# A change to a kernel

A Trainium2 kernel in Tile. Each change is traced through the code before it is run; then its result is given, and at the end why.

## The inputs

From the reference program:

~~~python
D_MODEL = 2048
BATCH = 1
SEQ = 256
DEPTH = 2
N_MIXERS = 2
N_CONV_LAYERS = (DEPTH + 1) // 2
N_RWKV_LAYERS = DEPTH // 2
CONV_WIDTH = 3
HEAD_SIZE = 64
N_HEADS = D_MODEL // HEAD_SIZE
D_DECAY_LORA = 96
D_AAA_LORA = 96
D_GATE_LORA = 256
D_FF = 5632
RMS_EPS = 1e-6
GN_EPS = 64e-5
L2_EPS = 1e-12
kernel_name = "hybrid_shortconv_rwkv7_convffn"
_first_inputs = setup_inputs
_narrow_inputs = setup_inputs
~~~

The reference program's inputs, by name, type and shape:

~~~text
x: float32 [1, 256, 2048]
norm_g: float32 [2, 4, 2048]
sc_w_in: float32 [1, 2048, 6144]
sc_conv: float32 [1, 3, 2048]
sc_w_out: float32 [1, 2048, 2048]
rw_mu: float32 [1, 6, 2048]
rw_wr: float32 [1, 2048, 2048]
rw_wk: float32 [1, 2048, 2048]
rw_wv: float32 [1, 2048, 2048]
rw_wo: float32 [1, 2048, 2048]
rw_w0: float32 [1, 2048]
rw_w1: float32 [1, 2048, 96]
rw_w2: float32 [1, 96, 2048]
rw_a0: float32 [1, 2048]
rw_a1: float32 [1, 2048, 96]
rw_a2: float32 [1, 96, 2048]
rw_g1: float32 [1, 2048, 256]
rw_g2: float32 [1, 256, 2048]
rw_kk: float32 [1, 2048]
rw_ka: float32 [1, 2048]
rw_rk: float32 [1, 32, 64]
rw_gn_g: float32 [1, 2048]
rw_gn_b: float32 [1, 2048]
ffn_w_up: float32 [2, 2048, 11264]
ffn_conv: float32 [2, 3, 11264]
ffn_conv_b: float32 [2, 11264]
ffn_w_down: float32 [2, 5632, 2048]
~~~

## The kernel

This version passes the check below. Parts that the changes do not touch are left out, as marked.

~~~python
from contextlib import ExitStack
from types import SimpleNamespace
import numpy as np
import concourse.bass as bass
import concourse.tile as tile
from concourse import mybir
from concourse._compat import with_exitstack
F32 = mybir.dt.float32
F32R = mybir.dt.float32r
F16 = mybir.dt.float16
AF = mybir.ActivationFunctionType
ALU = mybir.AluOpType
AX = mybir.AxisListType
PSUM = bass.MemoryType.PSUM
DRAM = bass.MemoryType.DRAM
P = 128
T = 256
NB = T // P
GC = 256
CH = 64
NCH = T // CH
HS = 64
RMS_EPS = 1e-6
GN_EPS = 64e-5
EM05 = 0.6065306597126334
LEVELS = (2, 4, 8, 16, 32)
NRES = 1024.0
C_ID = 0
C_MA = C_ID + P
C_MB = C_MA + P
C_LV = C_MB + P
C_M1 = C_LV + 64 * len(LEVELS)
C_I = C_M1 + 64
C_IND = C_I + 64
C_RST = C_IND + 2
C_N = C_RST + 2 * T
def constants():
    c = np.zeros((P, C_N), np.float32)
    c[:, C_ID:C_ID + P] = np.eye(P)
    r = np.arange(P)[:, None] % 64
    t = np.arange(64)[None, :]
    strict, incl = r < t, r <= t
    c[:, C_MA:C_MA + P] = np.concatenate([strict, incl], 1)
    c[:, C_MB:C_MB + P] = np.concatenate([incl, strict], 1)
    for i, m in enumerate(LEVELS):
        c[:, C_LV + 64 * i:C_LV + 64 * (i + 1)] = (r // (2 * m) == t // (2 * m)) & (r % (2 * m) >= m) & (t % (2 * m) < m)
# ... lines 47 to 49 left out
    c[64:, C_IND + 1] = 1
    c[:, C_RST:] = (np.arange(2 * T) % CH != 0)[None]
    return c
def vec_layout(D, FF):
    KT = D // P
    off, pos = {}, 0
    for name, n in [("sc", 3 * KT), ("mu", 6 * KT), ("w0", KT), ("a0", KT), ("kk", KT), ("ka", KT), ("rk", KT),
                    ("fc0", 3 * 2 * FF // P), ("fb0", 2 * FF // P), ("fc1", 3 * 2 * FF // P), ("fb1", 2 * FF // P)]:
        off[name] = pos
        pos += n
    return off, pos
@with_exitstack
def trunk(ctx: ExitStack, tc: tile.TileContext, x, ng, vec, cst, gnp, win, wout, up0, dn0, wl1, wv, wr, wk, wl2, wo,
          up1, dn1, out):
    nc = tc.nc
    D = x.shape[1]
    FF = dn0.shape[0] * P
    KT = D // P
    NG = D // GC
    NC5 = D // 512
    PAIRS = D // P
    VO, NV = vec_layout(D, FF)
    RAWW = min(2048, KT * GC)
    cpool = ctx.enter_context(tc.tile_pool(name="cpool", bufs=1))
    wraw = ctx.enter_context(tc.tile_pool(name="wraw", bufs=2))
    wspl = ctx.enter_context(tc.tile_pool(name="wspl", bufs=4))
    dram = ctx.enter_context(tc.tile_pool(name="dram", bufs=1, space=DRAM))
    vecs = cpool.tile([P, NV], F32, name="vecs")
    csts = cpool.tile([P, C_N], F32, name="csts")
    ident = csts[:, C_ID:C_ID + P]
    nhalf = cpool.tile([P, 8], F32, name="nhalf")
    nc.gpsimd.memset(nhalf, -0.5)
    def vcol(name, i):
        return vecs[:, VO[name] + i:VO[name] + i + 1]
    def load_w(src, pw):
        n = src.shape[-1]
        raw = wraw.tile([P, RAWW], F32, name="raw")
        nc.sync.dma_start(raw[:, :n], src)
        res = []
        for i in range(n // pw):
            hl = wspl.tile([P, 2, 1024], F32R, name="hl")
            s = raw[:, i * pw:(i + 1) * pw]
            nc.scalar.activation(hl[:, 0, :pw], s, AF.Copy)
            nc.vector.tensor_tensor(out=hl[:, 1, :pw], in0=s, in1=hl[:, 0, :pw].bitcast(F32), op=ALU.subtract)
            res.append(hl)
        return res
    def mm3(o, wh, wl, xh, xl, start, stop):
        nc.tensor.matmul(o, wh, xh, start=start, stop=False)
        nc.tensor.matmul(o, wh, xl, start=False, stop=False)
        nc.tensor.matmul(o, wl, xh, start=False, stop=stop)
    def split(hl_h, hl_l, src):
        nc.scalar.activation(hl_h, src, AF.Copy)
        nc.vector.tensor_tensor(out=hl_l, in0=src, in1=hl_h.bitcast(F32), op=ALU.subtract)
    def group_a(src, xs, ps):
        kt = 0
        for r in range(src.shape[-1] // RAWW):
            for hl in load_w(src[:, r * RAWW:(r + 1) * RAWW], 1024):
                for i in range(4):
                    for j in range(2):
                        c = i * GC + j * P
                        xh, xl = xs(kt, j)
                        mm3(ps[:, j, :T], hl[:, 0, c:c + P], hl[:, 1, c:c + P], xh, xl, kt == 0, kt == KT - 1)
                    kt += 1
    def proj_b(rows, get2, ppool, hpool):
        ps = [[ppool.tile([P, 512], F32, name="b") for _ in range(NC5)] for _ in range(NB)]
        nk = rows.shape[0]
        pw = min(1024, D)
        a = None
        for kt in range(nk):
            if kt % 2 == 0:
                src = get2(kt)
                a = hpool.tile([P, 2, 2, T], F32R, name="ahl")
                split(a[:, 0], a[:, 1], src)
            for pi, hl in enumerate(load_w(rows[kt], pw)):
                for blk in range(NB):
                    ah = a[:, 0, kt % 2, blk * P:(blk + 1) * P]
                    al = a[:, 1, kt % 2, blk * P:(blk + 1) * P]
                    for q in range(pw // 512):
                        o = ps[blk][pi * (pw // 512) + q]
                        mm3(o, ah, al, hl[:, 0, q * 512:(q + 1) * 512], hl[:, 1, q * 512:(q + 1) * 512],
                            kt == 0, kt == nk - 1)
        return ps
    def load_g(pool, i):
        g = pool.tile([P, D], F32, name="gb", bufs=2)
        nc.scalar.dma_start(g, ng[i:i + 1, :].partition_broadcast(P))
        return g
    def rstd(pool, acc):
        s = pool.tile([P, 1], F32, name="s")
        nc.vector.tensor_reduce(out=s, in_=acc, axis=AX.X, op=ALU.add)
        nc.vector.tensor_scalar(out=s, in0=s, scalar1=1.0, scalar2=RMS_EPS, op0=ALU.mult, op1=ALU.add)
        r = pool.tile([P, 1], F32, name="r")
        nc.gpsimd.tensor_tensor(out=r, in0=s, in1=nhalf[:, 0:1], op=ALU.pow)
        return r
    isd = float(D) ** -0.5
    def post(pool, ps, g, xres, blk):
        acc = pool.tile([P, NC5], F32, name="acc")
        us = []
        for n in range(NC5):
            sl = slice(n * 512, (n + 1) * 512)
            j = pool.tile([P, 512], F32, name="junk")
            nc.scalar.activation(j, ps[n], AF.Square, scale=isd, accum_out=acc[:, n:n + 1])
            u = pool.tile([P, 512], F32, name="u", bufs=2 * NC5)
            nc.vector.tensor_tensor(out=u, in0=ps[n], in1=g[:, sl], op=ALU.mult)
# ... lines 153 to 157 left out
    def pre(pool, ppool, g, xres, blk, evac):
        acc = pool.tile([P, NC5], F32, name="acc")
        for n in range(NC5):
            j = pool.tile([P, 512], F32, name="junk")
            nc.scalar.activation(j, xres[:, n * 512:(n + 1) * 512], AF.Square, scale=isd, accum_out=acc[:, n:n + 1])
        r = rstd(pool, acc)
        for n in range(NC5):
            sl = slice(n * 512, (n + 1) * 512)
            xn = pool.tile([P, 512], F32, name="xn")
            nc.vector.scalar_tensor_tensor(xn, xres[:, sl], r, g[:, sl], ALU.mult, ALU.mult)
            pt = ppool.tile([P, 4, P], F32, name="b")
            for i in range(4):
                nc.tensor.transpose(pt[:, i, :], xn[:, i * P:(i + 1) * P], ident)
            evac(pt, n * 4, blk)
    def evac_hl(xhl):
        def f(pt, kt0, blk):
            h = xhl[:, kt0:kt0 + 4, 0, blk * P:(blk + 1) * P]
            split(h, xhl[:, kt0:kt0 + 4, 1, blk * P:(blk + 1) * P], pt)
        return f
    def conv3(dst, ps, w, bias):
        if bias is None:
            nc.scalar.activation(dst, ps, AF.Identity, scale=w[2])
        else:
            nc.scalar.activation(dst, ps, AF.Identity, scale=w[2], bias=bias)
        nc.vector.scalar_tensor_tensor(dst[:, 1:], ps[:, :T - 1], w[1], dst[:, 1:], ALU.mult, ALU.add)
        nc.vector.scalar_tensor_tensor(dst[:, 2:], ps[:, :T - 2], w[0], dst[:, 2:], ALU.mult, ALU.add)
    def xsel(xhl):
        return lambda kt, j: (xhl[:, kt, 0, :], xhl[:, kt, 1, :])
    def conv_mixer(xhl, z, ppool, pool):
        for g in range(NG):
            cs = pool.tile([P, 2, T], F32, name="cs")
            hv = pool.tile([P, 2, T], F32, name="hv")
            y = pool.tile([P, 2, T], F32, name="y")
            for which in range(3):
                ps = ppool.tile([P, 2, 512], F32, name="a")
                group_a(win[3 * g + which], xsel(xhl), ps)
                if which == 0:
                    nc.scalar.activation(cs, ps[:, :, :T], AF.Copy)
                elif which == 1:
                    nc.vector.tensor_tensor(out=hv, in0=ps[:, :, :T], in1=cs, op=ALU.mult)
                    for j in range(2):
                        f = 2 * g + j
                        conv3(y[:, j], hv[:, j], [vcol("sc", t * KT + f) for t in range(3)], None)
                else:
                    nc.vector.tensor_tensor(out=z[:, 2 * g:2 * g + 2, :], in0=ps[:, :, :T], in1=y, op=ALU.mult)
    def ffn_up(xhl, ups, hid, fc, fb, ppool, pool):
        NF = FF // P
        for g in range(FF // GC):
            gate = pool.tile([P, 2, T], F32, name="gate")
            upv = pool.tile([P, 2, T], F32, name="upv")
            for which, dst in ((0, gate), (1, upv)):
                ps = ppool.tile([P, 2, 512], F32, name="a")
                group_a(ups[2 * g + which], xsel(xhl), ps)
                for j in range(2):
                    f = which * NF + 2 * g + j
                    conv3(dst[:, j], ps[:, j, :T], [vcol(fc, t * 2 * NF + f) for t in range(3)], vcol(fb, f))
                if which == 0:
                    nc.scalar.activation(gate, gate, AF.Silu)
            nc.vector.tensor_tensor(out=hid[:, 2 * g:2 * g + 2, :], in0=gate, in1=upv, op=ALU.mult)
    def rwkv(xT, ctx2):
        scr = SimpleNamespace(
            r=dram.tile([KT, P, T], F32, name="scr_r"),
            v=dram.tile([2, T, PAIRS * HS], F32, name="scr_v"),
            z=dram.tile([KT, P, T], F32, name="scr_z"))
        base = ctx2.enter_context(tc.tile_pool(name="rbase", bufs=1, side="right"))
        xv = base.tile([P, KT, 2, T], F32R, name="xkv")
        lhid = base.tile([P, 4, 2, T], F32R, name="lhid")
        hb = base.tile([P, 2, KT], F32, name="hb")
        hka = base.tile([P, 2, KT], F32, name="hka")
        i16 = base.tile([P, 64], F16, name="i16")
# ... lines 228 to 233 left out
        with tc.tile_pool(name="rvar", bufs=2) as vp, tc.tile_pool(name="rps", bufs=4, space=PSUM, reuse_waits="tile") as ppool:
            xx = vp.tile([P, KT, T], F32, name="xx", bufs=1)
# ... lines 236 to 238 left out
            def variant(m, k4, dst):
                xm = vp.tile([P, 4, T], F32, name="xm")
                for i in range(4):
                    kt = k4 + i
                    nc.vector.scalar_tensor_tensor(xm[:, i], xx[:, kt], vcol("mu", m * KT + kt), xT[:, kt, 1:T + 1],
                                                   ALU.mult, ALU.add)
                split(dst[:, :, 0, :], dst[:, :, 1, :], xm)
            for k4 in range(0, KT, 4):
                variant(3, k4, xv[:, k4:k4 + 4])
            for n in range(NC5):
                ps = ppool.tile([P, 2, 512], F32, name="a")
                kt = 0
                for r in range(KT * 512 // RAWW):
                    for hl in load_w(wv[n][:, r * RAWW:(r + 1) * RAWW], 1024):
                        for i in range(2):
                            for blk in range(NB):
                                mm3(ps[:, blk, :], xv[:, kt, 0, blk * P:(blk + 1) * P], xv[:, kt, 1, blk * P:(blk + 1) * P],
                                    hl[:, 0, i * 512:(i + 1) * 512], hl[:, 1, i * 512:(i + 1) * 512], kt == 0, kt == KT - 1)
                            kt += 1
                for blk in range(NB):
                    ve = vp.tile([P, 512], F32, name="ve")
                    nc.scalar.activation(ve, ps[:, blk, :], AF.Copy)
                    w = PAIRS * HS
                    for c0 in range(0, 512, min(512, w)):
                        col = n * 512 + c0
                        cw = min(512, w)
                        nc.scalar.dma_start(scr.v[col // w, blk * P:(blk + 1) * P, col % w:col % w + cw], ve[:, c0:c0 + cw])
            xr = vp.tile([P, KT, 2, T], F32R, name="xr", bufs=1)
            for k4 in range(0, KT, 4):
                variant(0, k4, xr[:, k4:k4 + 4])
            for g in range(NG):
                ps = ppool.tile([P, 2, 512], F32, name="a")
                group_a(wr[g], xsel(xr), ps)
                re = vp.tile([P, 2, T], F32, name="re")
                nc.scalar.activation(re, ps[:, :, :T], AF.Copy)
                nc.scalar.dma_start(scr.r[2 * g:2 * g + 2].rearrange("f p t -> p f t"), re)
            for which, ms in ((0, (1, 4)), (1, (5, 5))):
                ps = ppool.tile([P, 2, 512], F32, name="a")
                vts = {}
                def xs(kt, j):
                    m = ms[j]
                    if (kt // 4, m) not in vts:
                        vt = vp.tile([P, 4, 2, T], F32R, name=f"xl{j}", bufs=1)
                        variant(m, kt - kt % 4, vt)
                        vts[(kt // 4, m)] = vt
                    vt = vts[(kt // 4, m)]
                    return vt[:, kt % 4, 0, :], vt[:, kt % 4, 1, :]
                group_a(wl1[which], xs, ps)
                hf = vp.tile([P, 2, T], F32, name="hf")
                if which == 0:
                    nc.scalar.activation(hf[:, 0], ps[:, 0, :T], AF.Tanh)
                    nc.scalar.activation(hf[:, 1], ps[:, 1, :T], AF.Copy)
                else:
                    nc.scalar.activation(hf, ps[:, :, :T], AF.Tanh, scale=0.5)
                    nc.vector.tensor_scalar(out=hf, in0=hf, scalar1=0.5, scalar2=0.5, op0=ALU.mult, op1=ALU.add)
                split(lhid[:, 2 * which:2 * which + 2, 0, :], lhid[:, 2 * which:2 * which + 2, 1, :], hf)
            for k4 in range(0, KT, 4):
                variant(2, k4, xv[:, k4:k4 + 4])
        return scr, xv, lhid, hb, hka, i16
    def rwkv_heads(scr, xk, lhid, hb, hka, i16):
        with tc.tile_pool(name="kfm", bufs=1) as fm, tc.tile_pool(name="kx", bufs=2) as kx, \
                tc.tile_pool(name="kps", bufs=2, space=PSUM, reuse_waits="tile") as pa:
            def grp(a):
                return a.rearrange("p a (c t) -> p (a c) t", t=CH)
            def stage0(g, st):
                hl = load_w(wl2[g][:, :2 * GC], 2 * GC)[0]
                st.tw = kx.tile([P, 2, T], F32, name="tw")
                st.ta = kx.tile([P, 2, T], F32, name="ta")
                for which, dst in ((0, st.tw), (1, st.ta)):
                    ps = pa.tile([P, 2, T], F32, name="tl")
                    for j in range(2):
                        c = which * GC + j * P
                        mm3(ps[:, j], hl[:, 0, c:c + P], hl[:, 1, c:c + P], lhid[:, which, 0, :], lhid[:, which, 1, :],
                            True, True)
                        nc.scalar.activation(dst[:, j], ps[:, j], AF.Tanh, scale=0.5,
                                             bias=hb[:, which, 2 * g + j:2 * g + j + 1])
                    yield
                ps = pa.tile([P, 2, 512], F32, name="big", bufs=1)
                kt = 0
                for r in range(KT * GC // RAWW):
                    for hl in load_w(wk[g][:, r * RAWW:(r + 1) * RAWW], 1024):
                        for i in range(4):
                            for j in range(2):
                                c = i * GC + j * P
                                mm3(ps[:, j, :T], hl[:, 0, c:c + P], hl[:, 1, c:c + P], xk[:, kt, 0, :], xk[:, kt, 1, :],
                                    kt == 0, kt == KT - 1)
                            kt += 1
                            yield
                st.kr = kx.tile([P, 2, T], F32, name="kr")
                nc.scalar.activation(st.kr, ps[:, :, :T], AF.Copy)
                yield
            def stage1(g, st):
                tw, ta, kr = st.tw, st.ta, st.kr
                rr = fm.tile([P, 2, T], F32, name="rr")
                nc.gpsimd.dma_start(rr, scr.r[2 * g:2 * g + 2].rearrange("f p t -> p f t"))
                nc.vector.tensor_scalar(out=tw, in0=tw, scalar1=-0.5 * EM05, scalar2=-0.5 * EM05, op0=ALU.mult, op1=ALU.add)
                cc = fm.tile([P, 2, T], F32, name="cc")
                nc.vector.tensor_tensor_scan(cc.rearrange("p a t -> p (a t)"), csts[:, C_RST:C_RST + 2 * T],
                                             tw.rearrange("p a t -> p (a t)"), 0.0, ALU.mult, ALU.add)
                Pt = fm.tile([P, 8, CH + 1], F32, name="Pt")
                nc.gpsimd.memset(Pt[:, :, 0:1], 1.0)
                nc.scalar.activation(Pt[:, :, 1:], grp(cc), AF.Exp)
                pinv = fm.tile([P, 2, T], F32, name="pinv")
                nc.scalar.activation(pinv, cc, AF.Exp, scale=-1.0)
                st.pc = kx.tile([P, 2, NCH], F32, name="pc", bufs=3)
                nc.gpsimd.tensor_copy(st.pc.rearrange("p a c -> p (a c)"), Pt[:, :, CH])
                kf = fm.tile([P, 2, T], F32, name="kf")
                for j in range(2):
                    f = 2 * g + j
                    nc.scalar.activation(kf[:, j], ta[:, j], AF.Identity, scale=hka[:, 0, f:f + 1], bias=hka[:, 1, f:f + 1])
                nc.vector.scalar_tensor_tensor(ta, ta, 1.0, pinv, ALU.add, ALU.mult)
                nc.vector.tensor_tensor(out=kf, in0=kf, in1=pinv, op=ALU.mult)
                yield
                BK = fm.tile([P, 8, 3, CH], F32, name="BK")
                st.BK = BK
                kk = fm.tile([P, 2, T], F32, name="kk")
                sq = fm.tile([P, 2, T], F32, name="sq")
                for j in range(2):
                    nc.scalar.activation(kk[:, j], kr[:, j], AF.Identity, scale=vcol("kk", 2 * g + j))
                nc.scalar.activation(sq, kk, AF.Square)
                nc.vector.tensor_tensor(out=BK.rearrange("p (a c) s t -> p a c s t", a=2)[:, :, :, 1, :],
                                        in0=kr.rearrange("p a (c t) -> p a c t", t=CH),
                                        in1=kf.rearrange("p a (c t) -> p a c t", t=CH), op=ALU.mult)
                yield
                pss = pa.tile([P, 512], F32, name="tl")
                for j in range(2):
# ... lines 365 to 368 left out
                ri = fm.tile([P, 8], F32, name="ri")
                nc.vector.tensor_scalar(out=ri, in0=pss[:, 0:8], scalar1=1e-24, scalar2=None, op0=ALU.max)
                nc.gpsimd.tensor_tensor(out=ri, in0=ri, in1=nhalf, op=ALU.pow)
                prb = pa.tile([P, 512], F32, name="tl")
                rx = fm.tile([P, 8, 64], F32, name="rx")
                nc.scalar.activation(rx, ri.unsqueeze(2).broadcast_to([P, 8, 64]), AF.Copy)
                for j in range(2):
                    for b in range(NB):
                        i = 2 * j + b
                        nc.tensor.matmul(prb[:, i * P:(i + 1) * P], rx[:, 2 * i:2 * i + 2, :].rearrange("p a b -> p (a b)"),
                                         ident, start=True, stop=True)
                yield
                nc.vector.scalar_tensor_tensor(kk.rearrange("p a t -> p (a t)"), kk.rearrange("p a t -> p (a t)"), -1.0,
                                               prb, ALU.mult, ALU.mult)
                nc.vector.scalar_tensor_tensor(BK[:, :, 0, :], grp(ta), -0.5, grp(kk), ALU.mult, ALU.mult)
                nc.gpsimd.tensor_copy(BK[:, :, 2, :], BK[:, :, 0, :])
                FA = kx.tile([P, 2, 8, P], F32, name="FA")
                st.FA = FA
                for s, lo in ((0, 0), (1, 64)):
                    R = slice(lo, lo + 64)
                    ca, cr = (0, 64) if s == 0 else (64, 0)
                    nc.vector.tensor_tensor(out=FA[R, s, :, ca:ca + 64], in0=grp(kk)[R], in1=Pt[R, :, 0:CH], op=ALU.mult)
                    nc.vector.tensor_tensor(out=FA[R, s, :, cr:cr + 64], in0=grp(rr)[R], in1=Pt[R, :, 1:CH + 1], op=ALU.mult)
                yield
                rk = fm.tile([P, 8, CH], F32, name="rk")
                for s, lo in ((0, 0), (1, 64)):
                    R = slice(lo, lo + 64)
                    cr = 64 if s == 0 else 0
                    nc.gpsimd.tensor_tensor(out=rk[R], in0=FA[R, s, :, cr:cr + 64], in1=BK[R, :, 1, :], op=ALU.mult)
                pb = pa.tile([P, 512], F32, name="tl")
# ... lines 399 to 405 left out
                st.bon = kx.tile([P, NCH, 2], F32, name="bon", bufs=3)
                nc.vector.tensor_copy(st.bon.rearrange("p c a -> p (c a)"), pb[:, 0:8])
                yield
                LM = kx.tile([P, 8, P], F32, name="LM")
# ... lines 410 to 412 left out
                for a in range(2):
                    q = slice(a * NCH, (a + 1) * NCH)
                    pA = pa.tile([P, NCH, P], F32, name="tl")
# ... lines 416 to 422 left out
                    pB = pa.tile([P, NCH, P], F32, name="tl")
# ... lines 424 to 433 left out
                st.BT = kx.tile([P, 2, 2, NCH - 1, CH], F32, name="BT")
                for s, lo in ((0, 0), (1, 64)):
                    pt = pa.tile([P, 512], F32, name="tl")
# ... lines 437 to 444 left out
            def stage2(g, st):
                LM = st.LM
                st.T1 = kx.tile([P, NCH, 2, 2, HS], F32, name="T1")
# ... lines 448 to 453 left out
                def mm16(ps, lhsT, rhs):
                    for i in range(8):
                        for lo in (0, 64):
                            R = slice(lo, lo + 64)
                            nc.tensor.matmul(ps[R, i, :], lhsT[R, i, :], rhs(R, i), start=True, stop=True)
                def bc(col):
                    return csts[:, col:col + 64].unsqueeze(1).broadcast_to([P, 8, 64])
                LT = fm.tile([P, 8, CH], F16, name="LT")
                nc.scalar.activation(LT, LM[:, :, 0:64], AF.Copy)
                W = fm.tile([P, 8, CH], F16, name="W", bufs=2)
                nc.gpsimd.tensor_tensor(out=W, in0=LM[:, :, 0:64], in1=bc(C_M1), op=ALU.mult)
                nc.gpsimd.tensor_tensor(out=W, in0=W, in1=bc(C_I), op=ALU.add)
                ps = pa.tile([P, 8, CH], F32, name="inv")
                mm16(ps, W, lambda R, i: i16[R])
                X = fm.tile([P, 8, CH], F16, name="X", bufs=2)
                nc.scalar.activation(X, ps, AF.Copy)
                yield
                for li in range(len(LEVELS)):
                    ps = pa.tile([P, 8, CH], F32, name="inv")
                    mm16(ps, LT, lambda R, i: X[R, i, :])
                    Tt = fm.tile([P, 8, CH], F16, name="Tt")
                    nc.vector.tensor_tensor(out=Tt, in0=ps, in1=bc(C_LV + 64 * li), op=ALU.mult)
                    yield
                    ps = pa.tile([P, 8, CH], F32, name="inv")
                    mm16(ps, W, lambda R, i: Tt[R, i, :])
                    Xn = fm.tile([P, 8, CH], F16, name="X", bufs=2)
                    nc.vector.tensor_tensor(out=Xn, in0=ps, in1=X, op=ALU.add)
                    X = Xn
                    yield
                    ps = pa.tile([P, 8, CH], F32, name="inv")
                    mm16(ps, X, lambda R, i: i16[R])
                    W = fm.tile([P, 8, CH], F16, name="W", bufs=2)
                    nc.scalar.activation(W, ps, AF.Copy)
                    yield
                X32 = fm.tile([P, 8, CH], F32, name="X32")
                nc.scalar.activation(X32, X, AF.Copy)
                ps = pa.tile([P, 8, CH], F32, name="inv")
                mm16(ps, LM[:, :, 0:64], lambda R, i: X32[R, i, :])
                nc.vector.tensor_tensor(out=X32, in0=ps, in1=X, op=ALU.subtract)
                R16 = fm.tile([P, 8, CH], F16, name="R16")
# ... lines 494 to 496 left out
                ps = pa.tile([P, 8, CH], F32, name="inv")
                mm16(ps, R16, lambda R, i: W[R, i, :])
                st.W32 = fm.tile([P, 8, CH], F32, name="W32", bufs=2)
                nc.vector.scalar_tensor_tensor(st.W32, ps, 1.0 / NRES, W, ALU.mult, ALU.add)
                yield
            def stage3(g, st):
                FA, T1, LM, BT, W32 = st.FA, st.T1, st.LM, st.BT, st.W32
                Y = fm.tile([P, NCH, 2, HS], F32, name="Y")
                halves = ((0, slice(0, 64)), (1, slice(64, 128)))
                for c in range(NCH):
                    psF = pa.tile([P, 2, 2, HS], F32, name="mn")
# ... lines 508 to 510 left out
                    FE = fm.tile([P, 2, 2, HS], F32, name="FE", bufs=2)
                    nc.scalar.activation(FE, psF, AF.Copy)
                    yield
                    SP = None
                    if 0 < c < NCH - 1:
                        SP = fm.tile([P, 2, HS], F32, name="SP")
# ... lines 517 to 519 left out
                    psU = pa.tile([P, 2, HS], F32, name="mn")
# ... lines 521 to 526 left out
                    if c < NCH - 1:
                        psS = pa.tile([P, 2, HS], F32, name="mn")
# ... lines 529 to 540 left out
                    psY = pa.tile([P, 2, HS], F32, name="mn")
                    for a in range(2):
                        for s, R in halves:
                            O = slice(64, 128) if s == 0 else slice(0, 64)
# ... lines 545 to 549 left out
                gn = fm.tile([P, 2, 2, HS], F32, name="gn", bufs=2)
# ... lines 551 to 554 left out
                mn = fm.tile([P, 8], F32, name="mean")
# ... lines 556 to 558 left out
                y2 = fm.tile([P, 8, HS], F32, name="y2")
                nc.scalar.activation(y2, Y8, AF.Square, scale=HS ** -0.5)
                vr = fm.tile([P, 8], F32, name="vr")
                nc.vector.tensor_reduce(out=vr, in_=y2, axis=AX.X, op=ALU.add)
                nc.vector.tensor_scalar(out=vr, in0=vr, scalar1=1.0, scalar2=GN_EPS, op0=ALU.mult, op1=ALU.add)
                nc.gpsimd.tensor_tensor(out=vr, in0=vr, in1=nhalf, op=ALU.pow)
                yield
                bv = fm.tile([P, NCH, 2, HS], F32, name="bv")
                for s in range(2):
                    R = slice(64 * (1 - s), 64 * (1 - s) + 64)
# ... lines 569 to 573 left out
                nc.vector.tensor_tensor(out=Y, in0=Y, in1=bv, op=ALU.add)
                yield
                hl = load_w(wl2[g][:, 2 * GC:], 2 * GC)[0]
                ps = pa.tile([P, 2, T], F32, name="mn")
                for j in range(2):
                    for k in range(2):
                        c = k * GC + j * P
                        mm3(ps[:, j], hl[:, 0, c:c + P], hl[:, 1, c:c + P], lhid[:, 2 + k, 0, :], lhid[:, 2 + k, 1, :],
                            k == 0, k == 1)
                gT = fm.tile([P, 2, T], F32, name="gT")
                nc.scalar.activation(gT, ps, AF.Copy)
                yield
                pt = pa.tile([P, NCH, P], F32, name="mn")
                for c in range(NCH):
                    nc.tensor.transpose(pt[:, c, :], Y[:, c].rearrange("p a v -> p (a v)"), ident)
                zT = fm.tile([P, 2, T], F32, name="zT", bufs=2)
                for a in range(2):
                    for s in range(2):
                        nc.scalar.activation(zT[64 * s:64 * s + 64, a].rearrange("p (c t) -> p c t", t=CH),
                                             pt[64 * a:64 * a + 64, :, 64 * (1 - s):64 * (1 - s) + 64], AF.Copy)
                nc.gpsimd.tensor_tensor(out=zT, in0=zT, in1=gT, op=ALU.mult)
                nc.gpsimd.dma_start(scr.z[2 * g:2 * g + 2].rearrange("f p t -> p f t"), zT)
                yield
            sts = [SimpleNamespace() for _ in range(NG)]
            stages = (stage0, stage1, stage2, stage3)
# ... lines 599 to 604 left out
    def boundary(ppool, ps, gpost, gpre, xres, evac):
        with tc.tile_pool(name="nrm", bufs=2, reuse_waits="tile") as pool:
            ga = load_g(pool, gpost)
            gb = load_g(pool, gpre) if gpre is not None else None
            for b in range(NB):
                if ps is not None:
                    post(pool, ps[b], ga, xres[b], b)
                if gb is not None:
                    pre(pool, ppool, gb, xres[b], b, evac)
    nc.gpsimd.dma_start(csts, cst)
    nc.gpsimd.dma_start(vecs, vec)
    xdr = dram.tile([NB, P, D], F32, name="xdr")
    rx = ExitStack()
    lx = ExitStack()
    xpool = rx.enter_context(tc.tile_pool(name="xres", bufs=1, side="right"))
    xres = [xpool.tile([P, D], F32, name=f"xr{b}") for b in range(NB)]
    for b in range(NB):
        nc.gpsimd.dma_start(xres[b], x[b * P:(b + 1) * P, :])
    with tc.tile_pool(name="xhl0", bufs=1, side="right") as xp:
        xhl = xp.tile([P, KT, 2, T], F32R, name="xhl")
        with tc.tile_pool(name="psb", bufs=8, space=PSUM, reuse_waits="tile") as ppb, tc.tile_pool(name="nrm0", bufs=2, reuse_waits="tile") as pool:
            g0 = load_g(pool, 0)
            for b in range(NB):
                pre(pool, ppb, g0, xres[b], b, evac_hl(xhl))
        with tc.tile_pool(name="zp", bufs=1) as zp:
            z = zp.tile([P, KT, T], F32, name="z")
            with tc.tile_pool(name="psa", bufs=4, space=PSUM, reuse_waits="tile") as ppa, tc.tile_pool(name="cm", bufs=2) as pool:
                conv_mixer(xhl, z, ppa, pool)
            with tc.tile_pool(name="psb", bufs=8, space=PSUM, reuse_waits="tile") as ppb, tc.tile_pool(name="ah", bufs=2) as hp:
                ps = proj_b(wout, lambda kt: z[:, kt:kt + 2, :], ppb, hp)
                boundary(ppb, ps, 1, 2, xres, evac_hl(xhl))
        xtp = lx.enter_context(tc.tile_pool(name="xTp", bufs=1))
        xT = xtp.tile([P, KT, T + 1], F32, name="xT")
        hx = ExitStack()
        hpool = hx.enter_context(tc.tile_pool(name="hid", bufs=1))
        hid = hpool.tile([P, FF // P, T], F32, name="hid")
        with tc.tile_pool(name="psa", bufs=4, space=PSUM, reuse_waits="tile") as ppa, tc.tile_pool(name="fu", bufs=2) as pool:
            ffn_up(xhl, up0, hid, "fc0", "fb0", ppa, pool)
    with tc.tile_pool(name="psb", bufs=8, space=PSUM, reuse_waits="tile") as ppb, tc.tile_pool(name="ah", bufs=2) as hp:
        ps = proj_b(dn0, lambda kt: hid[:, kt:kt + 2, :], ppb, hp)
        def evac_f(pt, kt0, blk):
            nc.scalar.activation(xT[:, kt0:kt0 + 4, 1 + blk * P:1 + (blk + 1) * P], pt, AF.Copy)
        nc.gpsimd.memset(xT[:, :, 0:1], 0.0)
        boundary(ppb, ps, 3, 4, xres, evac_f)
# ... lines 649 to 651 left out
    rx.close()
    with ExitStack() as es:
        r = rwkv(xT, es)
        lx.close()
        rwkv_heads(*r)
        scr = r[0]
    with ExitStack() as es:
        xpool = es.enter_context(tc.tile_pool(name="xres", bufs=1, side="right"))
        xres = [xpool.tile([P, D], F32, name=f"xr{b}") for b in range(NB)]
        for b in range(NB):
            nc.gpsimd.dma_start(xres[b], xdr[b])
        xp = es.enter_context(tc.tile_pool(name="xhl1", bufs=1))
        xhl = xp.tile([P, KT, 2, T], F32R, name="xhl")
        with tc.tile_pool(name="psb", bufs=8, space=PSUM, reuse_waits="tile") as ppb, tc.tile_pool(name="ah", bufs=2) as hp:
            def getz(kt):
                zt = hp.tile([P, 2, T], F32, name="zt", bufs=4)
                nc.gpsimd.dma_start(zt, scr.z[kt:kt + 2].rearrange("f p t -> p f t"))
                return zt
            ps = proj_b(wo, getz, ppb, hp)
            boundary(ppb, ps, 5, 6, xres, evac_hl(xhl))
        with tc.tile_pool(name="hid", bufs=1) as hpool:
            hid = hpool.tile([P, FF // P, T], F32, name="hid")
            with tc.tile_pool(name="psa", bufs=4, space=PSUM, reuse_waits="tile") as ppa, tc.tile_pool(name="fu", bufs=2) as pool:
                ffn_up(xhl, up1, hid, "fc1", "fb1", ppa, pool)
            with tc.tile_pool(name="psb", bufs=8, space=PSUM, reuse_waits="tile") as ppb, tc.tile_pool(name="ah", bufs=2) as hp:
                ps = proj_b(dn1, lambda kt: hid[:, kt:kt + 2, :], ppb, hp)
# ... lines 678 to 680 left out
ORDER = ("x", "ng", "vec", "cst", "gnp", "win", "wout", "up0", "dn0", "wl1", "wv", "wr", "wk", "wl2", "wo", "up1", "dn1")
def layout(x, norm_g, sc_w_in, sc_conv, sc_w_out, rw_mu, rw_wr, rw_wk, rw_wv, rw_wo, rw_w0, rw_w1, rw_w2, rw_a0, rw_a1,
           rw_a2, rw_g1, rw_g2, rw_kk, rw_ka, rw_rk, rw_gn_g, rw_gn_b, ffn_w_up, ffn_conv, ffn_conv_b, ffn_w_down):
    D = x.shape[-1]
    FF = ffn_w_down.shape[1]
    KT, NG, NF = D // P, D // GC, FF // P
    def cols(w, n):
        k, c = w.shape
        return np.ascontiguousarray(w.reshape(k // P, P, c // n, n).transpose(2, 1, 0, 3)).reshape(c // n, P, k // P * n)
    def fm(v):
        return v.reshape(-1, P).T
    def padc(w):
        return np.concatenate([w, np.zeros((w.shape[0], P - w.shape[1]), w.dtype)], 1)
    def order2(w, n):
        c = cols(w, GC)
        c = c.reshape(n, c.shape[0] // n, *c.shape[1:])
        return np.ascontiguousarray(c.transpose(1, 0, 2, 3)).reshape(-1, *c.shape[2:])
    o = {}
    o["x"] = np.ascontiguousarray(x[0])
    o["ng"] = np.ascontiguousarray(norm_g.reshape(-1, D))
    vs = [fm(sc_conv[0]), fm(rw_mu[0]), fm(rw_w0[0]), fm(rw_a0[0]), fm(rw_kk[0]), fm(rw_ka[0]), fm(rw_rk[0]),
          fm(ffn_conv[0]), fm(ffn_conv_b[0]), fm(ffn_conv[1]), fm(ffn_conv_b[1])]
    o["vec"] = np.ascontiguousarray(np.concatenate(vs, 1))
    o["cst"] = constants()
    def heads(v):
        return v.reshape(-1, D // P, 2, HS).transpose(2, 0, 1, 3).reshape(2, -1, D // 2)
    o["gnp"] = np.ascontiguousarray(heads(np.stack([rw_gn_g[0], rw_gn_b[0]])))
    b, c, h = np.split(sc_w_in[0], 3, 1)
    o["win"] = order2(np.concatenate([c, h, b], 1), 3)
    o["wout"] = sc_w_out[0].reshape(KT, P, D)
    o["wo"] = rw_wo[0].reshape(KT, P, D)
    for i in range(2):
        o[f"up{i}"] = order2(ffn_w_up[i], 2)
        o[f"dn{i}"] = ffn_w_down[i].reshape(NF, P, D)
    o["wl1"] = cols(np.concatenate([padc(rw_w1[0]), padc(rw_a1[0]), rw_g1[0]], 1), GC)
    o["wv"] = cols(np.ascontiguousarray(heads(rw_wv[0]).transpose(1, 0, 2)).reshape(D, D), 512)
    o["wr"] = cols(rw_wr[0], GC)
    o["wk"] = cols(rw_wk[0], GC)
    pads = [np.ascontiguousarray(padc(w.T).T) for w in (rw_w2[0], rw_a2[0])]
    l2 = np.stack([pads[0], pads[1], rw_g2[0][:P], rw_g2[0][P:]])
    o["wl2"] = np.ascontiguousarray(l2.reshape(4, P, NG, GC).transpose(2, 1, 0, 3)).reshape(NG, P, 4 * GC)
    return {k: np.ascontiguousarray(o[k]) for k in ORDER}
def kernel(**inputs):
    import concourse.bacc as bacc
    from concourse.bass_utils import run_bass_kernel_spmd
    arrays = layout(**{k: np.asarray(v) for k, v in inputs.items()})
    nc = bacc.Bacc("TRN2", target_bir_lowering=False, num_devices=1)
    feed, args = {}, []
    for n, a in arrays.items():
        feed[f"in_{n}_dram"] = a
        args.append(nc.dram_tensor(f"in_{n}_dram", a.shape, mybir.dt.from_np(a.dtype), kind="ExternalInput").ap())
    shape = arrays["x"].shape
    args.append(nc.dram_tensor("out_0_dram", shape, F32, kind="ExternalOutput").ap())
    with tile.TileContext(nc) as tc:
        trunk(tc, *args)
    r = run_bass_kernel_spmd(nc, [feed], core_ids=[0])
    return r.results[0]["out_0_dram"].reshape(1, *shape)
~~~

## The check

Each version is built for the chip and then run in the instruction-level simulator with its race detector on. The run must end, and the outputs must be finite and agree with the reference within bounds. A version can fail by a data race, a semaphore race, a deadlock, NaN or inf, wrong values, a read of memory that it has not written, or a refusal by the build. The simulator fills memory that was never written with NaN and refuses most reads of bytes that still belong to an earlier tile. Tile gives a tile its slot at its first write; tiles of one tag take their slots in the order in which the code first writes them, while other ready work may be reordered; a deadlock over slots is found when the kernel is built. The race detector takes semaphore waits and drains, with what follows from them, as order. Queue order serves between TensorE's matmuls and transposes, except in the row-tile case below; on another engine it does not order a compute instruction's write after an earlier compute instruction's read, whatever the distance. It also counts as data races, when nothing orders them, two engines on one PSUM bank and 32-partition quadrant, reads included; two matmuls from different row tiles of one tiling mode into one bank and quadrant; and two Pool instructions in which different Q7 cores both read or both write the same 16 partitions, the cores being counted from each operand's start partition. A wait on an engine's compute instruction covers its earlier compute instructions. Most reads of SBUF or PSUM bytes last written under another tensor's name are refused, padding included.

## Change 1, to the kernel above

~~~diff
--- before.py
+++ after.py
@@ -69,7 +69,7 @@
     NC5 = D // 512
     PAIRS = D // P
     VO, NV = vec_layout(D, FF)
-    RAWW = min(2048, KT * GC)
+    RAWW = min(2048, KT * P * 2)
     cpool = ctx.enter_context(tc.tile_pool(name="cpool", bufs=1))
     wraw = ctx.enter_context(tc.tile_pool(name="wraw", bufs=2))
     wspl = ctx.enter_context(tc.tile_pool(name="wspl", bufs=4))
@@ -100,16 +100,19 @@
     def split(hl_h, hl_l, src):
         nc.scalar.activation(hl_h, src, AF.Copy)
         nc.vector.tensor_tensor(out=hl_l, in0=src, in1=hl_h.bitcast(F32), op=ALU.subtract)
-    def group_a(src, xs, ps):
+    def group_a(src, xs, ps, j):
         kt = 0
-        for r in range(src.shape[-1] // RAWW):
-            for hl in load_w(src[:, r * RAWW:(r + 1) * RAWW], 1024):
-                for i in range(4):
-                    for j in range(2):
-                        c = i * GC + j * P
-                        xh, xl = xs(kt, j)
-                        mm3(ps[:, j, :T], hl[:, 0, c:c + P], hl[:, 1, c:c + P], xh, xl, kt == 0, kt == KT - 1)
-                    kt += 1
+        for hl in load_w(src, 1024 if KT >= 8 else KT * P):
+            for i in range(min(8, KT)):
+                c = i * P
+                xh, xl = xs(kt, j)
+                mm3(ps, hl[:, 0, c:c + P], hl[:, 1, c:c + P], xh, xl, kt == 0, kt == KT - 1)
+                kt += 1
+                yield
+    def group2(src2, xs, ps):
+        for j in range(2):
+            for _ in group_a(src2[j], xs, ps[:, j, :], j):
+                pass
     def proj_b(rows, get2, ppool, hpool):
         ps = [[ppool.tile([P, 512], F32, name="b") for _ in range(NC5)] for _ in range(NB)]
         nk = rows.shape[0]
@@ -189,28 +192,28 @@
             hv = pool.tile([P, 2, T], F32, name="hv")
             y = pool.tile([P, 2, T], F32, name="y")
             for which in range(3):
-                ps = ppool.tile([P, 2, 512], F32, name="a")
-                group_a(win[3 * g + which], xsel(xhl), ps)
+                ps = ppool.tile([P, 2, T], F32, name="a")
+                group2(win[2 * (3 * g + which):], xsel(xhl), ps)
                 if which == 0:
-                    nc.scalar.activation(cs, ps[:, :, :T], AF.Copy)
+                    nc.scalar.activation(cs, ps, AF.Copy)
                 elif which == 1:
-                    nc.vector.tensor_tensor(out=hv, in0=ps[:, :, :T], in1=cs, op=ALU.mult)
+                    nc.vector.tensor_tensor(out=hv, in0=ps, in1=cs, op=ALU.mult)
                     for j in range(2):
                         f = 2 * g + j
                         conv3(y[:, j], hv[:, j], [vcol("sc", t * KT + f) for t in range(3)], None)
                 else:
-                    nc.vector.tensor_tensor(out=z[:, 2 * g:2 * g + 2, :], in0=ps[:, :, :T], in1=y, op=ALU.mult)
+                    nc.vector.tensor_tensor(out=z[:, 2 * g:2 * g + 2, :], in0=ps, in1=y, op=ALU.mult)
     def ffn_up(xhl, ups, hid, fc, fb, ppool, pool):
         NF = FF // P
         for g in range(FF // GC):
             gate = pool.tile([P, 2, T], F32, name="gate")
             upv = pool.tile([P, 2, T], F32, name="upv")
             for which, dst in ((0, gate), (1, upv)):
-                ps = ppool.tile([P, 2, 512], F32, name="a")
-                group_a(ups[2 * g + which], xsel(xhl), ps)
+                ps = ppool.tile([P, 2, T], F32, name="a")
+                group2(ups[2 * (2 * g + which):], xsel(xhl), ps)
                 for j in range(2):
                     f = which * NF + 2 * g + j
-                    conv3(dst[:, j], ps[:, j, :T], [vcol(fc, t * 2 * NF + f) for t in range(3)], vcol(fb, f))
+                    conv3(dst[:, j], ps[:, j], [vcol(fc, t * 2 * NF + f) for t in range(3)], vcol(fb, f))
                 if which == 0:
                     nc.scalar.activation(gate, gate, AF.Silu)
             nc.vector.tensor_tensor(out=hid[:, 2 * g:2 * g + 2, :], in0=gate, in1=upv, op=ALU.mult)
@@ -246,7 +249,7 @@
             for k4 in range(0, KT, 4):
                 variant(3, k4, xv[:, k4:k4 + 4])
             for n in range(NC5):
-                ps = ppool.tile([P, 2, 512], F32, name="a")
+                ps = ppool.tile([P, 2, 512], F32, name="v", bufs=2)
                 kt = 0
                 for r in range(KT * 512 // RAWW):
                     for hl in load_w(wv[n][:, r * RAWW:(r + 1) * RAWW], 1024):
@@ -267,13 +270,13 @@
             for k4 in range(0, KT, 4):
                 variant(0, k4, xr[:, k4:k4 + 4])
             for g in range(NG):
-                ps = ppool.tile([P, 2, 512], F32, name="a")
-                group_a(wr[g], xsel(xr), ps)
+                ps = ppool.tile([P, 2, T], F32, name="a")
+                group2(wr[2 * g:], xsel(xr), ps)
                 re = vp.tile([P, 2, T], F32, name="re")
-                nc.scalar.activation(re, ps[:, :, :T], AF.Copy)
+                nc.scalar.activation(re, ps, AF.Copy)
                 nc.scalar.dma_start(scr.r[2 * g:2 * g + 2].rearrange("f p t -> p f t"), re)
             for which, ms in ((0, (1, 4)), (1, (5, 5))):
-                ps = ppool.tile([P, 2, 512], F32, name="a")
+                ps = ppool.tile([P, 2, T], F32, name="a")
                 vts = {}
                 def xs(kt, j):
                     m = ms[j]
@@ -283,13 +286,13 @@
                         vts[(kt // 4, m)] = vt
                     vt = vts[(kt // 4, m)]
                     return vt[:, kt % 4, 0, :], vt[:, kt % 4, 1, :]
-                group_a(wl1[which], xs, ps)
+                group2(wl1[2 * which:], xs, ps)
                 hf = vp.tile([P, 2, T], F32, name="hf")
                 if which == 0:
-                    nc.scalar.activation(hf[:, 0], ps[:, 0, :T], AF.Tanh)
-                    nc.scalar.activation(hf[:, 1], ps[:, 1, :T], AF.Copy)
+                    nc.scalar.activation(hf[:, 0], ps[:, 0], AF.Tanh)
+                    nc.scalar.activation(hf[:, 1], ps[:, 1], AF.Copy)
                 else:
-                    nc.scalar.activation(hf, ps[:, :, :T], AF.Tanh, scale=0.5)
+                    nc.scalar.activation(hf, ps, AF.Tanh, scale=0.5)
                     nc.vector.tensor_scalar(out=hf, in0=hf, scalar1=0.5, scalar2=0.5, op0=ALU.mult, op1=ALU.add)
                 split(lhid[:, 2 * which:2 * which + 2, 0, :], lhid[:, 2 * which:2 * which + 2, 1, :], hf)
             for k4 in range(0, KT, 4):
@@ -313,19 +316,11 @@
                         nc.scalar.activation(dst[:, j], ps[:, j], AF.Tanh, scale=0.5,
                                              bias=hb[:, which, 2 * g + j:2 * g + j + 1])
                     yield
-                ps = pa.tile([P, 2, 512], F32, name="big", bufs=1)
-                kt = 0
-                for r in range(KT * GC // RAWW):
-                    for hl in load_w(wk[g][:, r * RAWW:(r + 1) * RAWW], 1024):
-                        for i in range(4):
-                            for j in range(2):
-                                c = i * GC + j * P
-                                mm3(ps[:, j, :T], hl[:, 0, c:c + P], hl[:, 1, c:c + P], xk[:, kt, 0, :], xk[:, kt, 1, :],
-                                    kt == 0, kt == KT - 1)
-                            kt += 1
-                            yield
+                ps = pa.tile([P, 2, T], F32, name="big")
+                for j in range(2):
+                    yield from group_a(wk[2 * g + j], xsel(xk), ps[:, j], j)
                 st.kr = kx.tile([P, 2, T], F32, name="kr")
-                nc.scalar.activation(st.kr, ps[:, :, :T], AF.Copy)
+                nc.scalar.activation(st.kr, ps, AF.Copy)
                 yield
             def stage1(g, st):
                 tw, ta, kr = st.tw, st.ta, st.kr
@@ -628,7 +623,7 @@
                 pre(pool, ppb, g0, xres[b], b, evac_hl(xhl))
         with tc.tile_pool(name="zp", bufs=1) as zp:
             z = zp.tile([P, KT, T], F32, name="z")
-            with tc.tile_pool(name="psa", bufs=4, space=PSUM, reuse_waits="tile") as ppa, tc.tile_pool(name="cm", bufs=2) as pool:
+            with tc.tile_pool(name="psa", bufs=8, space=PSUM, reuse_waits="tile") as ppa, tc.tile_pool(name="cm", bufs=2) as pool:
                 conv_mixer(xhl, z, ppa, pool)
             with tc.tile_pool(name="psb", bufs=8, space=PSUM, reuse_waits="tile") as ppb, tc.tile_pool(name="ah", bufs=2) as hp:
                 ps = proj_b(wout, lambda kt: z[:, kt:kt + 2, :], ppb, hp)
@@ -638,7 +633,7 @@
         hx = ExitStack()
         hpool = hx.enter_context(tc.tile_pool(name="hid", bufs=1))
         hid = hpool.tile([P, FF // P, T], F32, name="hid")
-        with tc.tile_pool(name="psa", bufs=4, space=PSUM, reuse_waits="tile") as ppa, tc.tile_pool(name="fu", bufs=2) as pool:
+        with tc.tile_pool(name="psa", bufs=8, space=PSUM, reuse_waits="tile") as ppa, tc.tile_pool(name="fu", bufs=2) as pool:
             ffn_up(xhl, up0, hid, "fc0", "fb0", ppa, pool)
     with tc.tile_pool(name="psb", bufs=8, space=PSUM, reuse_waits="tile") as ppb, tc.tile_pool(name="ah", bufs=2) as hp:
         ps = proj_b(dn0, lambda kt: hid[:, kt:kt + 2, :], ppb, hp)
@@ -671,7 +666,7 @@
             boundary(ppb, ps, 5, 6, xres, evac_hl(xhl))
         with tc.tile_pool(name="hid", bufs=1) as hpool:
             hid = hpool.tile([P, FF // P, T], F32, name="hid")
-            with tc.tile_pool(name="psa", bufs=4, space=PSUM, reuse_waits="tile") as ppa, tc.tile_pool(name="fu", bufs=2) as pool:
+            with tc.tile_pool(name="psa", bufs=8, space=PSUM, reuse_waits="tile") as ppa, tc.tile_pool(name="fu", bufs=2) as pool:
                 ffn_up(xhl, up1, hid, "fc1", "fb1", ppa, pool)
             with tc.tile_pool(name="psb", bufs=8, space=PSUM, reuse_waits="tile") as ppb, tc.tile_pool(name="ah", bufs=2) as hp:
                 ps = proj_b(dn1, lambda kt: hid[:, kt:kt + 2, :], ppb, hp)
@@ -692,9 +687,9 @@
     def padc(w):
         return np.concatenate([w, np.zeros((w.shape[0], P - w.shape[1]), w.dtype)], 1)
     def order2(w, n):
-        c = cols(w, GC)
-        c = c.reshape(n, c.shape[0] // n, *c.shape[1:])
-        return np.ascontiguousarray(c.transpose(1, 0, 2, 3)).reshape(-1, *c.shape[2:])
+        c = cols(w, P)
+        c = c.reshape(n, c.shape[0] // n // 2, 2, *c.shape[1:])
+        return np.ascontiguousarray(c.transpose(1, 0, 2, 3, 4)).reshape(-1, *c.shape[3:])
     o = {}
     o["x"] = np.ascontiguousarray(x[0])
     o["ng"] = np.ascontiguousarray(norm_g.reshape(-1, D))
@@ -712,10 +707,10 @@
     for i in range(2):
         o[f"up{i}"] = order2(ffn_w_up[i], 2)
         o[f"dn{i}"] = ffn_w_down[i].reshape(NF, P, D)
-    o["wl1"] = cols(np.concatenate([padc(rw_w1[0]), padc(rw_a1[0]), rw_g1[0]], 1), GC)
+    o["wl1"] = cols(np.concatenate([padc(rw_w1[0]), padc(rw_a1[0]), rw_g1[0]], 1), P)
     o["wv"] = cols(np.ascontiguousarray(heads(rw_wv[0]).transpose(1, 0, 2)).reshape(D, D), 512)
-    o["wr"] = cols(rw_wr[0], GC)
-    o["wk"] = cols(rw_wk[0], GC)
+    o["wr"] = cols(rw_wr[0], P)
+    o["wk"] = cols(rw_wk[0], P)
     pads = [np.ascontiguousarray(padc(w.T).T) for w in (rw_w2[0], rw_a2[0])]
     l2 = np.stack([pads[0], pads[1], rw_g2[0][:P], rw_g2[0][P:]])
     o["wl2"] = np.ascontiguousarray(l2.reshape(4, P, NG, GC).transpose(2, 1, 0, 3)).reshape(NG, P, 4 * GC)
~~~

### Trace

1. The hunks in order.
 - `RAWW = min(2048, KT * P * 2)`: width of tag `raw`.
 - `group_a` becomes a generator for one 128-column half `j`. `group2` runs j=0 to its end, then j=1, into `ps[:, j, :]`.
 - `conv_mixer`, `ffn_up`: PSUM tag "a" goes from [P,2,512] to [P,2,T]; weight index becomes `2 * (...)`.
 - `rwkv`: the V accumulator gets its own tag "v" with bufs=2. The `wr` and `wl1` loops use `group2`; their "a" tile is [P,2,T].
 - `stage0`: "big" becomes [P,2,T] at the pool's bufs=2, through `yield from group_a`.
 - Three `psa` pools go from bufs=4 to 8.
 - `layout`: `order2`, `wl1`, `wr`, `wk` are cut in columns of P.

2. RAWW. D=2048 gives KT=16. Before: min(2048, 16*256)=2048. After: min(2048, 16*128*2)=2048. Nothing changes. The V loop still makes 16*512/2048 = 4 loads of 2048 columns, each two `hl` of 1024.

3. Host layout against device index. `cols(w, P)` gives blocks of shape (128, 16*128=2048). For `win`, 6144/128 = 48 blocks are reshaped to (3, 8, 2, 128, 2048) and transposed to (8, 3, 2, ...). The flat index is 2*(3g+which)+j, which matches `win[2 * (3 * g + which):]` followed by `src2[j]`. The last trip, g=7, which=2, j=1, gives 47 of 48.
 For `up0`, 88 blocks become (2, 22, 2, ...); the last index is 2*(2*21+1)+1 = 87. For `wl1`, 512/128 = 4 blocks are w1, a1, g1 low and g1 high, at 2*which+j. For `wr` and `wk` the index is 2g+j, at most 15. These agree with the column order before the change.

4. `group_a` loop. `load_w(src, 1024)` with n=2048 returns two `hl`. i runs 0..7 with c = 0..896, so kt runs 0..15. Each `hl[:, 0, c:c + P]` lies within 1024. The flags are kt==0 and kt==15. Inside a half, weights and contraction index agree.

5. PSUM sharing. [P,2,256] fp32 is 2048 bytes, so both halves now lie in one bank. Does the start of j=1 damage j=0? The Trainium skill's PSUM page says `first_mm` clears bits over the whole bank, not data. Half j=0 is finished by then in queue order, so its sums stay. Half j=1 overwrites its own columns at kt=0 and adds after that. The result is right provided the two groups stay one after the other.

6. PSUM space. `psa`: 8 tiles of one bank, 8 banks. `rps`: "a" 4 banks, "v" 2 tiles of 2 banks, total 8. `kps`: "tl" 2, "big" 2, "inv" 2, "mn" 2, total 8 on the printed tags. All fit exactly.

7. The consumers. `nc.scalar.activation(cs, ps, AF.Copy)` has [P,2,T] on both sides. `conv3(dst[:, j], ps[:, j], ...)` receives [P,256] and uses `ps[:, :T - 1]`. The Tanh forms read `ps[:, 0]` and the whole `ps`, and the Copy beside the first reads `ps[:, 1]`. VectorE takes one PSUM input in each case. Shapes and engines are legal.

8. `stage0`. The two halves are run by `yield from`, so 32 yields replace 16. Does an `hl` held over eight yields block the tag with its 4 slots? `hl` tiles are first written in code order, and the readers of an older `hl` need only weights, `xk` or `lhid`, and a PSUM slot, none of which comes from a later `hl`. The driver of the generators is left out (within lines 599 to 604), so the interleave is not judged further. No printed line makes an older reader depend on a later `hl`.

9. `xs` for `xsel(xhl)`, `xsel(xr)`, `xsel(xk)`. These return slices of one whole resident tile whatever the order of kt and j. The new order is harmless there.

10. `xs` in the `wl1` loop is different: it makes tiles on demand, `vt = vp.tile([P, 4, 2, T], F32R, name=f"xl{j}", bufs=1)`, kept in `vts` under `(kt // 4, m)`. Pass which=0 has ms=(1,4). With j=0, keys (0,1),(1,1),(2,1),(3,1) go through `xl0`; each is used for four kt and never again. With j=1, keys (0,4)..(3,4) go through `xl1`. One slot each suffices.

11. Pass which=1 has ms=(5,5), so both halves share the key. Run by hand:
 - j=0, kt=0: (0,5) is absent, so tile A0 is made under `xl0` and written. kt=1..3 read A0.
 - kt=4: (1,5) is absent, so tile A1 is made under `xl0`, which has one slot.
 - kt=8 makes A2 and kt=12 makes A3.
 - j=1, kt=0: `(kt // 4, m) not in vts` is false, because (0,5) is there; A0 is returned and read at kt=0..3. Then A1, A2 and A3 are read likewise.
 In the code before, both j ran inside one kt, so A0's last reader was at kt=3, j=1, ahead of A1's first write. That order is gone.

12. What happens to the slot? A tile is released after all its accessors. A0's accessors include the j=1 matmuls at kt=0..3. So A1's first write, in `split(dst[:, :, 0, :], ...)`, must wait for those matmuls. The j=0 matmuls at kt=4..15 need A1, A2 and A3.

13. Can the j=1 matmuls at kt=0..3 go ahead of the j=0 ones at kt=4..15? Their weights would allow it: `hl` has four slots, and the two halves need two each. Their output is `ps[:, 1, :]`, in the same tile and bank as `ps[:, 0, :]`. Tile tracks accesses of one PSUM tensor by bank, and two TensorE instructions on one bank get queue order, so the j=1 matmul follows the earlier j=0 matmuls of that bank. The cycle is: A1's write waits for A0's release; that waits for j=1 kt=0..3; that follows j=0 kt=4..15; that needs A1.

14. Is there another way out? If bank order were not kept, on a chip the j=1 start at kt=0 would clear the bits under the unfinished j=0 half, and its next matmul would overwrite its partial sum: wrong values in the gate rows. Reading A0 after its slot is overwritten would be a stale read, but the release covers all accessors, so the schedule waits instead. The slot cycle is met first, when the kernel is built.

15. Weighing. Layout, indices, bank counts and consumer shapes all hold. The one fault is `xl0` with bufs=1 in pass which=1: four tiles must be live across j=0 and j=1, and one slot exists. KT=16 makes it certain, since four keys occur. The forecast is a deadlock over slots, found by the build; wrong values is the distant alternative.

Verdict before the run: it deadlocks (chance of passing: 3 in 100).

### Result

The version deadlocked.

~~~text
DeadlockException: Deadlock detected!
Tile xl0_12478 (needed by I-12484, InstActivation from kernel.py::101) is waiting for a slot of tag 'xl0' (without tag= or offset=, a tile's tag is its name) of pool 'rvar' (bufs=1); all of that tag's slots are held by xl0_12458.
Tile hl_12641 (needed by I-12642, InstActivation from kernel.py::92) is waiting for a slot of tag 'hl' (without tag= or offset=, a tile's tag is its name) of pool 'wspl' (bufs=4); all of that tag's slots are held by hl_12452, hl_12455, hl_12540, hl_12543.
Tile xm_12519 (needed by I-12520, InstTensorScalarPtr from kernel.py::246) is waiting for a slot of tag 'xm' (without tag= or offset=, a tile's tag is its name) of pool 'rvar' (bufs=2); all of that tag's slots are held by xm_12479, xm_12499.
Tile raw_12721 (needed by I-12722, InstDMACopy from kernel.py::87) is waiting for a slot of tag 'raw' (without tag= or offset=, a tile's tag is its name) of pool 'wraw' (bufs=2); all of that tag's slots are held by raw_12639, raw_12665.
If the tiles on a line above must be live at the same time, raise bufs= for their tag or give some of them another tag.
  line 729, in kernel: with tile.TileContext(nc) as tc:
~~~

## Trying a fix

Steps 11 to 13 found it: `xl0_12478` is A1, `xl0_12458` is A0, held for `j=1`. The waits on `hl`, `xm` and `raw` are work queued behind. Four slots would add 24 KiB a partition to a nearly full SBUF; keying by `j` gives each half its own short-lived tiles.

~~~diff
--- before.py
+++ after.py
@@ -281,9 +281,9 @@
                 def xs(kt, j):
                     m = ms[j]
-                    if (kt // 4, m) not in vts:
+                    if (kt // 4, m, j) not in vts:
                         vt = vp.tile([P, 4, 2, T], F32R, name=f"xl{j}", bufs=1)
                         variant(m, kt - kt % 4, vt)
-                        vts[(kt // 4, m)] = vt
-                    vt = vts[(kt // 4, m)]
+                        vts[(kt // 4, m, j)] = vt
+                    vt = vts[(kt // 4, m, j)]
                     return vt[:, kt % 4, 0, :], vt[:, kt % 4, 1, :]
                 group2(wl1[2 * which:], xs, ps)
~~~

In pass which=1 the `j=1` half now misses the cache and recomputes its four tiles under `xl1`, so every tile of either tag is last read before its successor is needed. No slot or byte is added, and pass which=0 is unchanged. The remaining risk is a fault hidden so far, in `stage0` with `big` at two slots or in the left-out driver; PSUM still totals 8 banks, so a pass is likely. Chance of passing: 90 in 100.

The patched version passed the check.

The run confirms that the `vts` key was at fault and that no second fault lay behind it for the check, `big` at two slots and the left-out stage driver included; the version was not run on a chip. The patch cures the fault. It gives up sharing in pass which=1: four `variant` calls are made again for `j=1`. Whether four slots of `xl0` would fit in SBUF was not tested by the run.

## Why change 1 failed

The rule is one of slots: a tile that is still to be read keeps its slot, and a tag whose slots are all held cannot move on while the work that would free one needs the next tile. It comes from Tile's release of a tile after all its accessors. What protected these lines before the change was the loop with j inside kt: both halves took their last read of a cached tile before the next was written, although `xs`, its key and `bufs=1` were the same.

On a chip. The build stops while the instructions are being ordered, so no program exists and nothing reaches a chip.

The trace in hindsight. Steps 11 to 13 decided it, with one slot, four tiles, a second reading of the first and the same-bank order that keeps that reading behind the `j=0` matmuls. The same-bank order that step 13 used to close the cycle is not named by the message, and the patched version does not test it, since its `j=1` half reads no tile of the `j=0` half.

Step 8 found no `hl` block arising in `stage0`, and the pass agrees. Step 14's alternative did not occur. The stage driver, which the trace left open, passed the check with the new yields of `stage0`.

To carry over. When a loop nest is turned inside out, check each tile that an inner helper makes on demand and caches: count how many cached tiles are read again in the later outer trip, and compare that with the bufs of their tag.
